# A change to a kernel

A Trainium2 kernel in raw Bass. Each change is traced through the code before it is run; then its result is given, and at the end why.

## The inputs

From the reference program:

~~~python
D_MODEL = 1024
BATCH = 1
SEQ = 512
DEPTH = 2
N_MEM = 256
HEAD_DIM = 64
ROPE_DIM = HEAD_DIM // 4
ROPE_THETA = 500000.0
RMS_EPS = 1e-6
N_TOK_HEADS = 12
N_MEM_HEADS = 4
MIX_WIDTH = (N_TOK_HEADS + N_MEM_HEADS) * HEAD_DIM
MEM_Q = N_MEM_HEADS * HEAD_DIM
D_FF = ((8 * D_MODEL // 3 + 255) // 256) * 256
Q_BLOCK = 128
DSA_KV_RANK = 128
DSA_NOPE = HEAD_DIM - ROPE_DIM
IDX_HEADS = 8
IDX_DIM = 64
DSA_TOPK_MAX = 256
DSA_COLS = [N_TOK_HEADS * HEAD_DIM, DSA_KV_RANK, ROPE_DIM,
            IDX_HEADS * IDX_DIM, IDX_DIM, IDX_HEADS, MEM_Q]
NSA_GROUPS = 2
NSA_HPG = N_TOK_HEADS // NSA_GROUPS
CMP_LEN = 32
CMP_STRIDE = 16
CMP_HIDDEN = 128
SLC_LEN = 64
SLC_TOP_MAX = 16
WIN = 512
NSA_Q_BLOCK = 64
FORCE_SCORE = 1e9
NSA_KV = NSA_GROUPS * HEAD_DIM
NSA_COLS = [N_TOK_HEADS * HEAD_DIM, NSA_KV, NSA_KV, NSA_KV, NSA_KV, NSA_KV, NSA_KV,
            N_TOK_HEADS * 3, MEM_Q]
N_A = (DEPTH + 1) // 2
N_B = DEPTH // 2
N_MIXERS = 2
N_GLA_LAYERS = (DEPTH + 1) // 2
def setup_inputs(seed=0):
    out = dict(first_inputs(seed))
    for name, value in second_inputs(seed + 1).items():
        if name != "x":
            out[name + "_2"] = value
    return out
def setup_inputs(seed=0):
    import zlib
    import numpy as np
    out = dict(_drawn_inputs(seed))
    spreads = {}
    factors = {'mem_norm': 8.0,
     'dsa_ckv_norm': 4.453,
     'nsa_cmp_pos_k': 64.0,
     'gla_b_gate_up_2': 8.0,
     'swa_sinks_2': 8.0,
     'ffn_norm': 3.913,
     'nsa_cmp_pos_v': 5.606,
     'nsa_cmp_k_w1': 4.038,
     'nsa_cmp_k_w2': 3.84}
    for name, (base, spread) in spreads.items():
        noise = np.random.default_rng([zlib.crc32(name.encode()), seed]).standard_normal(out[name].shape)
        drawn = base * np.exp(spread * noise) if base else spread * noise
        out[name] = __import__('jax').numpy.asarray(drawn.astype(out[name].dtype))
    for name, factor in factors.items():
        out[name] = (out[name] * factor).astype(out[name].dtype)
    return out
~~~

## The kernel

This version passes the check below. Parts that the changes do not touch are left out, as marked.

~~~python
import math
from contextlib import ExitStack
import numpy as np
import concourse.bass as bass
from concourse import mybir
F32 = mybir.dt.float32
F32R = mybir.dt.float32r
BF16 = mybir.dt.bfloat16
I32 = mybir.dt.int32
ALU = mybir.AluOpType
ACT = mybir.ActivationFunctionType
AX = mybir.AxisListType
P = 128
SEQ, D, N_MEM, DEPTH = 512, 1024, 256, 2
KT = D // P
TT = SEQ // P
HD, ROPE = 64, 16
TOK_HEADS, MEM_HEADS = 12, 4
RANK, IDX_HEADS, IDX_DIM, TOPK = 128, 8, 64, 128
# ... lines 20 to 22 left out
N_CMP = (SEQ - 32) // 16 + 1
CMP_PAIRS = 16
GLA_HEADS, GLA_CHUNK = 4, 64
N_CHUNK = SEQ // GLA_CHUNK
GATE_NORM = 16.0
SWA_PAIRS = 8
# ... lines 29 to 31 left out
RING = 4
RAW = 2
AHEAD = RING - 1
# ... lines 35 to 38 left out
def plan():
    jobs = [("memsum", 0)]
# ... lines 41 to 48 left out
    for l in range(DEPTH):
        if l == 1:
            for s in ("kc", "vc"):
                jobs += [(f"{s}{g}", 1) for g in range(2)]
            jobs += [(f"ks{g}", 1) for g in range(2)] + [(f"kw{g}", 1) for g in range(2)]
# ... lines 54 to 61 stand in the diff
        jobs += [(f"sum.ffn{l}", 0)]
        jobs += [(f"up{l}.{j}", 1) for j in range(2 * FT)]
# ... lines 64 to 86 left out
JOB, CHUNK, SMALL = {}, {}, {}
# ... lines 88 to 92 left out
N_CHUNKS = _chunks
SUMS = ["mem", "attn0", "ffn0", "attn1", "ffn1", "final", "mixpre0", "mixpost0", "mlppre0", "mlppost0",
        "mixpre1", "mixpost1", "mlppre1", "mlppost1"]
# ... lines 96 to 102 stand in the diff
           [("swa0", 4, 0), ("swa1", 4, 0)]]
def attention_unit(kind, u):
    if kind.startswith("nsa"):
        hh, r = divmod(u, 9)
# ... lines 107 to 110 left out
def attention_stream(eng, passes, begin, pair_of_heads):
    for n, (kind, pairs, pair) in enumerate(passes):
        per = PER_PAIR[kind]
        follow = passes[n + 1] if n + 1 < len(passes) else None
        if n == 0:
            begin(lambda u: (kind, pair, u, 0))
        if pairs > 1:
            with eng.Fori(0, pairs - 1) as i:
                pair_of_heads(per, lambda u: (kind, pair, u, i) if u < per else (kind, pair, u - per, i + 1))
        def at(u):
            if u < per:
                return kind, pair, u, pairs - 1
            return (follow[0], follow[2], u - per, 0) if follow else None
        pair_of_heads(per, at)
# ... lines 125 to 130 left out
def program(nc, A):
    with ExitStack() as ctx:
        def sb(name, shape, dt=F32, where=ctx):
            return where.enter_context(nc.sbuf_tensor(name, shape, dt))
        def sem(name):
            return ctx.enter_context(nc.semaphore(name))
# ... lines 137 to 139 left out
        tmp = sb("tmp", [P, 2, SEQ])
        sq = sb("sq", [P, 2, SEQ])
        sqacc = sb("sqacc", [P, SEQ])
        std = sb("std", [P, SEQ])
        rstd = sb("rstd", [P, SEQ])
# ... lines 145 to 152 left out
        masks_b = sb("masks_b", [P, 2 * P + TT * 32], BF16)
        ident_b = sb("ident_b", [P, P], BF16)
# ... lines 155 to 161 left out
        k_mem = sb("k_mem", [P, DEPTH, 2, N_MEM])
# ... lines 163 to 165 left out
        psum_p = sb("psum_p", [P, 6])
# ... lines 167 to 204 stand in the diff
            k_cmp = sb("k_cmp", [P, 2 * N_CMP], where=s)
            v_cmp = sb("v_cmp", [P, 2, TT * HD + TT], where=s)
# ... lines 207 to 223 stand in the diff
            gv = sb("gv", [P, TT, D], where=s)
# ... lines 225 to 240 left out
        with ExitStack() as s:
            sq_q = sb("sq_q", [P, KT, SEQ], where=s)
            sk = sb("sk", [P, 2, SEQ], where=s)
# ... lines 244 to 250 stand in the diff
            m = sb("m", [P, KT, SEQ], where=s)
        bank = [ctx.enter_context(nc.psum_tensor(f"bank{b}", [P, SEQ], F32)) for b in range(8)]
        score_bank, probT_bank, o_bank = bank[2:4], bank[4:6], bank[6:8]
        consts_in, mem_in, x_in = sem("consts_in"), sem("mem_in"), sem("x_in")
        cmp_in, gla_in, swa_in = sem("cmp_in"), sem("gla_in"), sem("swa_in")
# ... lines 256 to 260 left out
        consts_made = sem("consts_made")
        sq_done, sq_added = sem("sq_done"), sem("sq_added")
        h_made, h_rounded, h_ready = sem("h_made"), sem("h_rounded"), sem("h_ready")
        act_made, act_rounded, act_ready = sem("act_made"), sem("act_rounded"), sem("act_ready")
        x_normed, x_added = sem("x_normed"), sem("x_added")
# ... lines 266 to 272 stand in the diff
        rawmax_ready, sum_ready, rinv_ready, sink_ready = sem("rawmax_ready"), sem("sum_ready"), sem("rinv_ready"), sem("sink_ready")
        oscale_ready = sem("oscale_ready")
        cat_rounded = sem("cat_rounded")
        cmp_built, gelu_done = sem("cmp_built"), sem("gelu_done")
        g_absed, g_logged, g_cummed, g_exped, g_ended, g_gated = (sem("g_absed"), sem("g_logged"), sem("g_cummed"),
# ... lines 278 to 286 left out
        def wait_evacuated(eng, name, later=0):
            n = JOB[name]
            eng.wait_ge(evacuated[n % 2], n // 2 + 1 + later)
# ... lines 290 to 295 left out
        def of(name):
            return bank[JOB[name] % 2]
        ROPES = ["kidx"] + [f"qidx{j}" for j in range(4)] + ["dsa_k"] + [f"q0.{j}" for j in range(6)] + \
                [f"{s}{g}" for s in ("ks", "kw") for g in range(2)] + [f"q1.{j}" for j in range(6)]
        def rope_tile(name):
# ... lines 301 to 307 left out
            if name.startswith("q0."):
# ... lines 309 to 323 stand in the diff
            def load(t, per=0, i=0):
                if per or t >= RAW:
                    sp.wait_ge(lo_ready, t - RAW + 1 + per * i)
                src = A["weights"][t] if not per else \
# ... lines 328 to 331 left out
            loops = (N_CHUNKS - RAW) // RAW
# ... lines 333 to 338 left out
        def _(pool):
            def rest(t, per=0, i=0):
# ... lines 341 to 352 stand in the diff
                if per or n >= 2:
# ... lines 354 to 365 left out
            def column_tile(name, hs=(h_hi, h_lo), n=SEQ, last=True, norm=None):
                t = CHUNK[name]
                bank_free(JOB[name])
                chunk_ready(t)
                for k in range(KT):
                    if norm:
                        normed(norm, k)
                    r = three(of(name)[:, 0:n], slot(t, k), (hs[0][:, k, :], hs[1][:, k, :]), k == 0, last and k == KT - 1)
                if last:
                    r.then_inc(chunks_used, 1)
# ... lines 376 to 394 left out
            def rope(name):
                job = f"rope.{name}"
                bank_free(JOB[job])
                wait_evacuated(pe, name)
                nc.tensor.matmul(of(job)[:, :], perm[:, :], rope_tile(name)[0], start=True, stop=True).then_inc(small_done, 1)
            def index_scores(qt):
                for h in range(IDX_HEADS):
# ... lines 402 to 405 left out
                    nc.tensor.matmul(score_bank[n % 2][:, 0:(qt + 1) * P], qidx[o:o + HD, h // 2, qt * P:(qt + 1) * P],
                                     kidx[o:o + HD, 0:(qt + 1) * P], start=True, stop=True).then_inc(idx_ready, 1)
            def scores(kind, pair, u, i):
# ... lines 409 to 443 stand in the diff
                for n in range(1 if compressed(kind, u) else len(key_tiles(kind, qt, br))):
                    r = nc.tensor.transpose(probT_bank[g % 2][:, n * P:(n + 1) * P], prob[:, g % 2, n * P:(n + 1) * P], ident[:, :])
# ... lines 446 to 452 stand in the diff
                if compressed(kind, u):
# ... lines 454 to 456 left out
                kts = key_tiles(kind, qt, br)
# ... lines 458 to 468 left out
            def attention_begin(at):
                scores(*at(0))
                scores(*at(1))
                transposes(*at(0))
            def pair_of_heads(per, at):
                for u in range(per):
                    if at(u + 2):
                        scores(*at(u + 2))
                    if at(u + 1):
# ... lines 478 to 484 stand in the diff
                    bank_free(JOB[name])
# ... lines 486 to 522 left out
            column_tile("ckv", norm="attn0")
# ... lines 524 to 526 left out
            column_tile("kidx")
# ... lines 528 to 532 left out
            token_tile("widx", width=IDX_HEADS)
            column_tile("dsa_k", last=False)
            pe.wait_ge(ckv_normed, 1)
            nc.tensor.matmul(of("dsa_k")[:, :], w_uk[:, :], ckv_n[:, :], start=False, stop=True).then_inc(chunks_used, 1)
            bank_free(JOB["dsa_v"])
            for a in range(TT):
                r = nc.tensor.matmul(of("dsa_v")[:, a * HD:(a + 1) * HD], ckv_n[:, a * P:(a + 1) * P], w_uv[:, :], start=True, stop=True)
# ... lines 540 to 551 left out
            for j in range(2):
                column_tile(f"qmem0.{j}")
# ... lines 554 to 559 stand in the diff
                    for s_ in ("kc", "vc", "ks", "kw"):
# ... lines 561 to 574 left out
                    wait_evacuated(pe, "cmp_hk")
                    nc.tensor.matmul(of("cmp_k")[:, 0:2 * N_CMP], cmp_w2k[:, :], cmp_hk[:, :], start=True, stop=True).then_inc(small_done, 1)
                    bank_free(JOB["cmp_v"])
                    wait_evacuated(pe, "cmp_hv")
                    for g in range(2):
# ... lines 580 to 597 stand in the diff
                wait_evacuated(pe, f"cat{l}.{KT - 1}")
# ... lines 599 to 660 left out
            for l in range(DEPTH):
                if l == 1:
# ... lines 663 to 667 left out
                    for j in range(KT):
# ... lines 669 to 674 stand in the diff
                    wait_evacuated(pe, f"scat.{KT - 1}")
# ... lines 676 to 685 left out
        def _(act):
# ... lines 687 to 701 left out
            def move(name, out, src=None, func=ACT.Copy, **how):
                product(name)
                nc.scalar.activation(out, of(name)[:, 0:SEQ] if src is None else src, func, **how).then_inc(evacuated[JOB[name] % 2], 1)
# ... lines 705 to 716 left out
            def index_relu(qt):
                n_ = (qt + 1) * P
                for h in range(IDX_HEADS):
                    n = (qt - 1) * IDX_HEADS + h
                    act.wait_ge(idx_ready, n + 1)
# ... lines 722 to 730 stand in the diff
                if compressed(kind, u):
                    nc.scalar.activation(prob[:, g % 2, 0:P], c_shift[:, :, :].rearrange("p a c -> p (a c)"), ACT.Exp).then_inc(probs_ready, 1)
# ... lines 733 to 736 left out
                if kind.startswith("swa"):
                    head = (8 * int(kind[3]) + u // 4) + 2 * i
                    nc.scalar.activation(sinkexp[:, s4:s4 + 1], sinks[:, bass.ds(head, 1)], ACT.Exp,
# ... lines 740 to 746 stand in the diff
                nc.scalar.activation(probT[:, g % 2, 0:n], probT_bank[g % 2][:, 0:n], ACT.Copy).then_inc(probT_ready[g % 2], 1)
            def attention_begin(at):
                exponentials(*at(0))
            def pair_of_heads(per, at):
                for u in range(per):
                    if at(u + 1):
                        exponentials(*at(u + 1))
                    if u % 2 == 0:
                        move_transposed(*at(u))
# ... lines 756 to 843 left out
            move("widx", widx[:, :, :], of("widx")[:, 0:TT * IDX_HEADS].rearrange("p (a n) -> p a n", a=TT),
                 scale=IDX_HEADS ** -0.5 * IDX_DIM ** -0.5)
# ... lines 846 to 857 stand in the diff
            for l in range(DEPTH):
                if l == 1:
# ... lines 860 to 863 left out
                    act.dma_start(cmp_w2k[:, :], A["cmp_w2k"]).then_inc(cmp_in, 16)
                    act.dma_start(cmp_w2v[:, :], A["cmp_w2v"]).then_inc(cmp_in, 16)
                    deviation("sum.attn1")
                    round_norm("attn1", h_hi)
# ... lines 868 to 876 stand in the diff
                    move("cmp_k", k_cmp[:, :], of("cmp_k")[:, 0:2 * N_CMP])
                    product("cmp_v")
                    for a in range(TT):
                        rows = slice(32 * a, 32 * a + 32)
# ... lines 881 to 890 stand in the diff
                    attention_stream(act, STREAMS[1], attention_begin, pair_of_heads)
# ... lines 892 to 951 left out
            for l in range(DEPTH):
                if l == 1:
                    act.dma_start(sv_b[0:1, :], A["sv_b"]).then_inc(swa_in, 16)
                    deviation("sum.mixpre1")
# ... lines 956 to 965 stand in the diff
                    split_ahead(CHUNK[f"mix{l}.{j}"])
# ... lines 967 to 986 left out
        def _(dve):
# ... lines 988 to 1017 left out
            def rope(name):
                raw, out, t = rope_tile(name)
                wait_evacuated(dve, name)
                if ROPES.index(name):
                    dve.wait_ge(roped, ROPES.index(name))
                nc.vector.tensor_tensor(t[:, 0, :], raw, rope_c[:, :], ALU.mult).then_inc(dve_step, 1)
                steps[0] += 1
                job = f"rope.{name}"
                wait_product(dve, job)
                nc.vector.tensor_tensor(t[:, 1, :], of(job)[:, :], rope_s[:, :], ALU.mult).then_inc(evacuated[JOB[job] % 2], 1)
                dve.wait_ge(dve_step, steps[0])
                wait_evacuated(dve, job)
                nc.vector.tensor_tensor(out, t[:, 0, :], t[:, 1, :], ALU.add).then_inc(roped, 1)
# ... lines 1031 to 1045 left out
            def index_top(qt):
                n = (qt + 1) * P
                if qt:
                    for _ in range(TOPK // 8):
                        step(nc.vector.max(top8[:, :], score[:, 0:n]))
                        step(nc.vector.match_replace(score[:, 0:n], top8[:, :], score[:, 0:n], -3e38))
# ... lines 1052 to 1068 stand in the diff
                g, s4 = UNIT0[kind] + pair * per + u, u % (6 if kind.startswith("nsa") else 4)
                dve.wait_ge(scores_ready, g + 1 + per * i)
                if compressed(kind, u):
                    src = score_bank[g % 2][:, 0:P].rearrange("p (a c) -> p a c", a=TT)
# ... lines 1073 to 1079 left out
                src = score_bank[g % 2][:, 0:P * len(key_tiles(kind, qt, br))]
                if kind.startswith("swa"):
# ... lines 1082 to 1084 left out
                    head = 8 * group + u // 4 + 2 * i
                    nc.vector.tensor_tensor(nmax[:, s4:s4 + 1], rawmax[:, s4:s4 + 1], nsinks[:, bass.ds(head, 1)], ALU.min).then_inc(max_ready, 1)
                else:
# ... lines 1088 to 1101 stand in the diff
                if kind.startswith("mem"):
                    c = (TOK_HEADS + 2 * pair + hh) * HD
# ... lines 1104 to 1135 left out
                if nsa:
                    dve.wait_ge(o_done, g + 2 + per * i)
                    nc.vector.scalar_tensor_tensor(o_tok[:, qt, of_head], out[:, 0:HD], factor, o_tok[:, qt, of_head], ALU.mult, ALU.add).then_inc(o_done, 1)
# ... lines 1139 to 1145 stand in the diff
                for u in range(per):
                    if u % 2:
# ... lines 1148 to 1155 stand in the diff
                    name = f"{prefix}.{j}"
                    dve.wait_ge(cat_rounded, KT * n + j + 1)
                    nc.vector.tensor_tensor(h_lo[:, j, :], of(name)[:, :], h_hi[:, j, :].bitcast(F32), ALU.subtract).then_inc(evacuated[JOB[name] % 2], 1)
# ... lines 1159 to 1220 left out
            nc.vector.scalar_tensor_tensor(ckv_n[:, :], ckv[:, :], col("ckv"), rstd[:, :], ALU.mult, ALU.mult).then_inc(ckv_normed, 1)
            index_top(0)
            for name in ROPES[0:6]:
                rope(name)
# ... lines 1225 to 1239 stand in the diff
                    inverse("sum.attn1")
# ... lines 1241 to 1246 left out
                    for c, s_ in enumerate("kv"):
                        for g in range(2):
                            name = f"{s_}c{g}"
                            wait_product(dve, name)
                            src = of(name)
                            for half in range(2):
                                rows = slice(HD * half, HD * half + HD)
# ... lines 1254 to 1257 left out
                                ins = nc.vector.tensor_tensor(out, win, pos, ALU.add)
# ... lines 1259 to 1270 stand in the diff
                for j in range(KT):
# ... lines 1272 to 1335 left out
            for l in range(DEPTH):
                if l == 1:
# ... lines 1338 to 1340 left out
                    for j in range(KT):
# ... lines 1342 to 1349 stand in the diff
                for j in range(KT):
# ... lines 1351 to 1401 left out
    q, ckv, k_rope, q_idx, k_idx, w_idx, q_mem = np.split(w, np.cumsum([768, 128, 16, 512, 64, 8]).tolist(), 1)
# ... lines 1403 to 1447 left out
    same = (a[:, None] // GLA_CHUNK == a[None, :] // GLA_CHUNK) & (a[:, None] <= a[None, :])
# ... lines 1449 to 1453 left out
        for name, src in (("attn", "attn_norm"), ("ffn", "ffn_norm"), ("mem", "mem_norm"), ("mixpre", "ln_mix_pre_2"),
                          ("mixpost", "ln_mix_post_2"), ("mlppre", "ln_mlp_pre_2"), ("mlppost", "ln_mlp_post_2")):
# ... lines 1456 to 1479 left out
def build(nc, arrays):
    A = {n[3:]: nc.dram_tensor(n, a.shape, mybir.dt.from_np(a.dtype), kind="ExternalInput").ap() for n, a in arrays.items()}
    A["out"] = nc.dram_tensor("out", (KT, P, SEQ), F32, kind="ExternalOutput").ap()
# ... lines 1483 to 1491 left out
~~~

## The check

Each version is built for the chip and then run in the instruction-level simulator with its race detector on. The run must end, and the outputs must be finite and agree with the reference within bounds. A version can fail by a data race, a semaphore race, a deadlock, NaN or inf, wrong values, a read of memory that it has not written, or a refusal by the build. The simulator fills memory that was never written with NaN and refuses most reads of bytes that still belong to an earlier tile.

## Change 1, to the kernel above

~~~diff
--- before.py
+++ after.py
@@ -54,8 +54,10 @@
             jobs += [("cmp_hk", 0), ("cmp_hv", 0)]
             jobs += [(f"rope.ks{g}", 0) for g in range(2)] + [(f"rope.kw{g}", 0) for g in range(2)]
             jobs += [("cmp_k", 0), ("cmp_v", 0)]
-            jobs += [(f"q1.{j}", 1) for j in range(6)]
-            jobs += [("vs", 1), ("vw", 1), ("gates", 1)] + [(f"rope.q1.{j}", 0) for j in range(6)]
+            jobs += [("q1.0", 1)]
+            for j in range(1, 6):
+                jobs += [(f"q1.{j}", 1), (f"rope.q1.{j - 1}", 0)]
+            jobs += [("vs", 1), ("rope.q1.5", 0), ("vw", 1), ("gates", 1)]
             jobs += [(f"qmem1.{j}", 1) for j in range(2)]
         jobs += [(f"cat{l}.{j}", 0) for j in range(KT)]
         jobs += [(f"wo{l}.{j}", 1) for j in range(KT)]
@@ -96,7 +98,7 @@
 NORMS = ["mem0", "mem1", "attn0", "ffn0", "attn1", "ffn1", "mixpre0", "mlppre0", "mixpre1", "mlppre1"]
 UNITS = [("dsa", 48), ("mem0", 16), ("nsa0", 54), ("nsa1", 54), ("mem1", 16), ("swa0", 32), ("swa1", 32)]
 UNIT0 = {n: sum(c for _, c in UNITS[:k]) for k, (n, _) in enumerate(UNITS)}
-PAIR0 = {"dsa": 0, "mem0": 6, "nsa0": 8, "nsa1": 11, "mem1": 14, "swa0": 16, "swa1": 20}
+STAGED = {"dsa": 0, "mem0": 12, "nsa0": 16, "nsa1": 22, "mem1": 28, "swa0": 32, "swa1": 40}
 PER_PAIR = {n: 18 if n.startswith("nsa") else 8 for n, _ in UNITS}
 STREAMS = [[("dsa", 6, 0), ("mem0", 1, 0), ("mem0", 1, 1)],
            [("nsa0", 3, 0), ("nsa1", 3, 0), ("mem1", 1, 0), ("mem1", 1, 1)],
@@ -167,38 +169,39 @@
         sinkexp = sb("sinkexp", [P, 6])
         rinv = sb("rinv", [P, 6])
         oscale = sb("oscale", [P, 6])
-        def attention_memory(where, n):
-            return (sb(f"qs{n}", [P, SEQ], where=where), sb(f"prob{n}", [P, 2, SEQ], where=where),
-                    sb(f"probT{n}", [P, 2, SEQ], where=where), sb(f"o_tok{n}", [P, TT, D], where=where))
+        prob, probT = tmp, sq
+        q_plain, q_pos0 = std, rstd
         with ExitStack() as s:
             memx = sb("memx", [P, KT, N_MEM], where=s)
             mem_hi = [sb(f"mem_hi{l}", [P, KT, N_MEM], F32R, s) for l in range(DEPTH)]
             mem_lo = [sb(f"mem_lo{l}", [P, KT, N_MEM], F32R, s) for l in range(DEPTH)]
         with ExitStack() as s:
-            q0 = sb("q0", [P, 6, SEQ], where=s)
+            q_dsa = sb("q_dsa", [P, TOK_HEADS, SEQ], F32R, s)
+            k_dsa = [sb(f"k_dsa_{part}", [P, SEQ], F32R, s) for part in ("hi", "lo")]
+            dsa_v = sb("dsa_v", [P, TT, HD], where=s)
+            dsa_mask = sb("dsa_mask", [P, TT, SEQ], BF16, s)
             qmem0 = sb("qmem0", [P, 2, SEQ], where=s)
-            ckv = sb("ckv", [P, SEQ], where=s)
-            ckv_n = sb("ckv_n", [P, SEQ], where=s)
-            dsa_k = sb("dsa_k", [P, SEQ], where=s)
-            qidx = sb("qidx", [P, 4, SEQ], where=s)
-            kidx = sb("kidx", [P, SEQ], where=s)
-            widx = sb("widx", [P, TT, IDX_HEADS], where=s)
-            dsa_v = sb("dsa_v", [P, TT, HD], where=s)
-            score = sb("score", [P, SEQ], where=s)
-            top8 = sb("top8", [P, 8], where=s)
-            relu_l = sb("relu_l", [P, 2, SEQ], where=s)
-            dsa_mask = sb("dsa_mask", [P, TT, SEQ], BF16, s)
-            rope_t0 = sb("rope_t0", [P, 2, SEQ], where=s)
-            qs0, prob0, probT0, o_tok0 = attention_memory(s, 0)
+            with ExitStack() as s2:
+                q0 = sb("q0", [P, 6, SEQ], where=s2)
+                ckv = sb("ckv", [P, SEQ], where=s2)
+                ckv_n = sb("ckv_n", [P, SEQ], where=s2)
+                dsa_k = sb("dsa_k", [P, SEQ], where=s2)
+                qidx = sb("qidx", [P, 4, SEQ], where=s2)
+                kidx = sb("kidx", [P, SEQ], where=s2)
+                widx = sb("widx", [P, TT, IDX_HEADS], where=s2)
+                score = sb("score", [P, SEQ], where=s2)
+                top8 = sb("top8", [P, 8], where=s2)
+                relu_l = sb("relu_l", [P, 2, SEQ], where=s2)
+                rope_t0 = sb("rope_t0", [P, 2, SEQ], where=s2)
+            q_stage0 = sb("q_stage0", [P, 2, SEQ], F32R, s)
+            o_tok0 = sb("o_tok0", [P, TT, D], where=s)
         with ExitStack() as s:
             act_hi = sb("act_hi", [P, FT, SEQ], F32R, s)
             act_lo = sb("act_lo", [P, FT, SEQ], F32R, s)
         with ExitStack() as s:
             q1 = sb("q1", [P, 6, SEQ], where=s)
-            q1r = sb("q1r", [P, 6, SEQ], where=s)
             qmem1 = sb("qmem1", [P, 2, SEQ], where=s)
-            ks = sb("ks", [P, 2, SEQ], where=s)
-            kw = sb("kw", [P, 2, SEQ], where=s)
+            k_nsa = [sb(f"k_nsa_{part}", [P, 4, SEQ], F32R, s) for part in ("hi", "lo")]
             vs = sb("vs", [P, TT, P], where=s)
             vw = sb("vw", [P, TT, P], where=s)
             gates = sb("gates", [P, TT, 3 * TOK_HEADS], where=s)
@@ -207,17 +210,21 @@
             c_max = sb("c_max", [P, TT, 1], where=s)
             c_shift = sb("c_shift", [P, TT, 32], where=s)
             c_scale = sb("c_scale", [P, TT, 1], where=s)
-            rope_t1 = sb("rope_t1", [P, 2, SEQ], where=s)
-            qr1 = sb("qr1", [P, SEQ], where=s)
+            cmp_hk = sb("cmp_hk", [P, 2 * N_CMP], where=s)
+            cmp_hv = sb("cmp_hv", [P, 2, TT, 32], where=s)
+            cmp_w2k = sb("cmp_w2k", [P, P], where=s)
+            cmp_w2v = sb("cmp_w2v", [P, HD], where=s)
+            cmp_pos = [sb(f"cmp_pos{c}", [P, CMP_PAIRS], where=s) for c in "kv"]
+            with ExitStack() as s2:
+                q1r = sb("q1r", [P, 2, SEQ], where=s2)
+                k_raw = sb("k_raw", [P, 4, SEQ], where=s2)
+                rope_t1 = sb("rope_t1", [P, 2, SEQ], where=s2)
+            q_stage1 = sb("q_stage1", [P, 2, SEQ], F32R, s)
+            o_tok1 = sb("o_tok1", [P, TT, D], where=s)
             with ExitStack() as s2:
                 cmp_w1 = [sb(f"cmp_w1{c}", [P, CMP_PAIRS, P], where=s2) for c in "kv"]
-                cmp_w2k = sb("cmp_w2k", [P, P], where=s2)
-                cmp_w2v = sb("cmp_w2v", [P, HD], where=s2)
-                cmp_pos = [sb(f"cmp_pos{c}", [P, CMP_PAIRS], where=s2) for c in "kv"]
                 cmp_x = [sb(f"cmp_x{c}", [P, CMP_PAIRS, 2, N_CMP], where=s2) for c in "kv"]
-                cmp_hk = sb("cmp_hk", [P, 2 * N_CMP], where=s2)
-                cmp_hv = sb("cmp_hv", [P, 2, TT, 32], where=s2)
-            qs1, prob1, probT1, o_tok1 = attention_memory(s, 1)
+            q_nsa = sb("q_nsa", [P, TOK_HEADS, SEQ], F32R, s)
         with ExitStack() as s:
             gq = sb("gq", [P, 4, SEQ], where=s)
             gk = sb("gk", [P, 4, SEQ], where=s)
@@ -244,7 +251,10 @@
             sv = sb("sv", [P, TT, P], where=s)
             sv_b = sb("sv_b", [1, P], where=s)
             one_row = sb("one_row", [1, P], where=s)
-            qs2, prob2, probT2, o_tok2 = attention_memory(s, 2)
+            k_swa = [sb(f"k_swa_{part}", [P, 2, SEQ], F32R, s) for part in ("hi", "lo")]
+            q_swa = sb("q_swa", [P, 2 * SWA_PAIRS, SEQ], F32R, s)
+            q_stage2 = sb("q_stage2", [P, 2, SEQ], F32R, s)
+            o_tok2 = sb("o_tok2", [P, TT, D], where=s)
         with ExitStack() as s:
             mact_hi = sb("mact_hi", [P, HALF_FT, SEQ], F32R, s)
             mact_lo = sb("mact_lo", [P, HALF_FT, SEQ], F32R, s)
@@ -266,7 +276,8 @@
         ckv_normed, roped = sem("ckv_normed"), sem("roped")
         idx_ready, idx_relu, idx_added, idx_chain = sem("idx_ready"), sem("idx_relu"), sem("idx_added"), sem("idx_chain")
         dsa_masked = sem("dsa_masked")
-        q_staged = sem("q_staged")
+        q_staged, pos0_staged = sem("q_staged"), sem("pos0_staged")
+        q_rounded, q_split, k_rounded, k_split = sem("q_rounded"), sem("q_split"), sem("k_rounded"), sem("k_split")
         scores_ready, max_ready, probs_ready = sem("scores_ready"), sem("max_ready"), sem("probs_ready")
         transposed, pv_done, o_done = sem("transposed"), sem("pv_done"), sem("o_done")
         probT_ready = [sem("probT_ready0"), sem("probT_ready1")]
@@ -309,15 +320,20 @@
                 t = q0[:, int(name[3]), :]
                 return t, t, rope_t0
             if name.startswith("q1."):
-                return q1[:, int(name[3]), :], q1r[:, int(name[3]), :], rope_t1
-            t = (ks if name[1] == "s" else kw)[:, int(name[2]), :]
+                return q1[:, int(name[3]), :], q1r[:, int(name[3]) % 2, :], rope_t1
+            t = k_raw[:, 2 * (name[1] == "w") + int(name[2]), :]
             return t, t, rope_t1
-        def attention(kind):
-            if kind in ("dsa", "mem0"):
-                return qs0, prob0, probT0, o_tok0
-            if kind in ("nsa0", "nsa1", "mem1"):
-                return qs1, prob1, probT1, o_tok1
-            return qs2, prob2, probT2, o_tok2
+        def output_of(kind):
+            return {"dsa": o_tok0, "mem0": o_tok0, "nsa0": o_tok1, "nsa1": o_tok1, "mem1": o_tok1}.get(kind, o_tok2)
+        def split_queries(kind):
+            return {"dsa": (q_dsa, 0, 0), "nsa0": (q_nsa, 0, 6), "nsa1": (q_nsa, 6, 6), "swa0": (q_swa, 0, 12), "swa1": (q_swa, 8, 12)}[kind]
+        def staged(kind):
+            return {"d": q_stage0, "n": q_stage1, "s": q_stage2}[kind[0]]
+        def both_heads(kind, j, tile):
+            q = split_queries(kind)[0]
+            for hh in range(2):
+                rows, others = slice(HD * hh, HD * hh + HD), slice(HD - HD * hh, P - HD * hh)
+                yield tile[rows, :], q[rows, 2 * j + hh, :], q[others, 2 * j + hh, :]
         block = ctx.enter_context(nc.Block())
         @block.sync
         def _(sp):
@@ -341,12 +357,53 @@
                 pool.wait_ge(hi_ready, t + 1 + per * i)
                 nc.gpsimd.tensor_tensor(w_lo[:, t % RING, :], w_raw[:, t % RAW, :],
                                         w_hi[:, t % RING, :].bitcast(F32), ALU.subtract).then_inc(lo_ready, 1)
-            loops = N_CHUNKS // RING
-            with pool.Fori(0, loops) as i:
-                for u in range(RING):
-                    rest(u, RING, i)
-            for t in range(loops * RING, N_CHUNKS):
-                rest(t)
+            def rests(t, end):
+                while t < end and t % RING:
+                    rest(t)
+                    t += 1
+                loops = (end - t) // RING
+                if loops:
+                    with pool.Fori(0, loops) as i:
+                        for u in range(RING):
+                            rest(t + u, RING, i)
+                for t in range(t + loops * RING, end):
+                    rest(t)
+            def stage(hh, kind, pair, u, i):
+                rows = slice(HD * hh, HD * hh + HD)
+                before = STAGED[kind] + 2 * pair + hh + 2 * i
+                if not isinstance(before, int) or before:
+                    pool.wait_ge(q_staged, before)
+                if kind.startswith("mem"):
+                    src = (qmem0 if kind == "mem0" else qmem1)[rows, pair, :]
+                    nc.gpsimd.tensor_copy(q_plain[rows, :], src).then_inc(q_staged, 1)
+                    return
+                if kind.startswith("nsa"):
+                    src = q1[rows, bass.ds(i + 3 * int(kind[3]), 1), :].rearrange("p a n -> p (a n)")
+                    nc.gpsimd.tensor_copy(q_pos0[rows, :], src).then_inc(pos0_staged, 1)
+                    pool.wait_ge(pos0_staged, 6 * int(kind[3]) + hh + 1 + 2 * i)
+                q, head, _ = split_queries(kind)
+                src = q[:, bass.ds(head + hh + 2 * i, 1), :].rearrange("p a n -> p (a n)")
+                nc.gpsimd.tensor_copy(staged(kind)[:, hh, :], src).then_inc(q_staged, 1)
+            def attention_begin(at):
+                for hh in range(2):
+                    stage(hh, *at(0))
+            def pair_of_heads(per, at):
+                for hh in range(2):
+                    if at(per):
+                        kind, pair, u, i = at((hh + 1) * per // 2 - 1)
+                        pool.wait_ge(scores_ready, UNIT0[kind] + pair * per + u + 1 + per * i)
+                        stage(hh, *at(per))
+            start = 0
+            for passes, after, heads, last in ((STREAMS[0], "wo0.0", 12, "qmem0.1"), (STREAMS[1], "wo1.0", 24, "qmem1.1"),
+                                               (STREAMS[2], "mix1.0", 40, None)):
+                rests(start, CHUNK[after] + AHEAD)
+                start = CHUNK[after] + AHEAD
+                pool.wait_ge(q_split, heads)
+                if last:
+                    for name in (last[:-1] + "0", last):
+                        wait_evacuated(pool, name)
+                attention_stream(pool, passes, attention_begin, pair_of_heads)
+            rests(start, N_CHUNKS)
         @block.tensor
         def _(pe):
             def bank_free(n, per=0, i=0):
@@ -409,35 +466,37 @@
                 hh, qt, br = attention_unit(kind, u)
                 per, o, l = PER_PAIR[kind], HD * hh, int(kind[3]) if kind[3:] else 0
                 g = UNIT0[kind] + pair * per + u
-                out, qs = score_bank[g % 2], attention(kind)[0]
-                if u == 0:
-                    pe.wait_ge(q_staged, PAIR0[kind] + pair + 1 + i)
+                out = score_bank[g % 2]
+                if u % (per // 2) == 0:
+                    pe.wait_ge(q_staged, STAGED[kind] + 2 * pair + hh + 1 + 2 * i)
                 pe.wait_ge(probs_ready, g + 1 + per * i)
                 if compressed(kind, u):
                     nc.tensor.matmul(out[:, 0:P], ident_b[:, :], masks_b[:, 2 * P:3 * P], start=True, stop=False)
                     for a in range(TT):
-                        r = nc.tensor.matmul(out[:, 32 * a:32 * a + N_CMP], qr1[o:o + HD, a * P:(a + 1) * P],
+                        r = nc.tensor.matmul(out[:, 32 * a:32 * a + N_CMP], q_pos0[o:o + HD, a * P:(a + 1) * P],
                                              k_cmp[o:o + HD, l * N_CMP:(l + 1) * N_CMP], start=False, stop=a == TT - 1)
                     r.then_inc(scores_ready, 1)
                     return
                 kts = key_tiles(kind, qt, br)
                 n = len(kts) * P
+                if kind.startswith("mem"):
+                    nc.tensor.matmul(out[:, 0:n], q_plain[o:o + HD, qt * P:(qt + 1) * P], k_mem[o:o + HD, l, pair, :],
+                                     start=True, stop=True).then_inc(scores_ready, 1)
+                    return
+                q = staged(kind)[:, hh, qt * P:(qt + 1) * P]
                 if kind == "dsa":
-                    k, mask = dsa_k[o:o + HD, 0:n], dsa_mask[:, qt, 0:n]
-                elif kind.startswith("mem"):
-                    k, mask = k_mem[o:o + HD, l, pair, :], None
+                    ks, mask = [k[:, 0:n] for k in k_dsa], dsa_mask[:, qt, 0:n]
                 elif kind.startswith("swa"):
-                    k, mask = sk[o:o + HD, l, kts[0] * P:(qt + 1) * P], masks_b[:, 2 * P - n:2 * P]
+                    ks, mask = [k[:, l, kts[0] * P:(qt + 1) * P] for k in k_swa], masks_b[:, 2 * P - n:2 * P]
                 else:
-                    k, mask = (ks if br == 1 else kw)[o:o + HD, l, 0:n], masks_b[:, P:2 * P]
-                r = nc.tensor.matmul(out[:, 0:n], qs[o:o + HD, qt * P:(qt + 1) * P], k, start=True, stop=mask is None)
-                if mask is not None:
-                    m0 = n - P if kind.startswith("nsa") else 0
-                    r = nc.tensor.matmul(out[:, m0:n], ident_b[:, :], mask, start=False, stop=True)
-                r.then_inc(scores_ready, 1)
+                    ks, mask = [k[:, 2 * (br - 1) + l, 0:n] for k in k_nsa], masks_b[:, P:2 * P]
+                for part, k in enumerate(ks):
+                    nc.tensor.matmul(out[:, 0:n], q, k, start=part == 0, stop=False)
+                m0 = n - P if kind.startswith("nsa") else 0
+                nc.tensor.matmul(out[:, m0:n], ident_b[:, :], mask, start=False, stop=True).then_inc(scores_ready, 1)
             def transposes(kind, pair, u, i):
                 _, qt, br = attention_unit(kind, u)
-                per, prob = PER_PAIR[kind], attention(kind)[1]
+                per = PER_PAIR[kind]
                 g = UNIT0[kind] + pair * per + u
                 pe.wait_ge(probs_ready, g + 3 + per * i)
                 pe.wait_ge(probT_ready[g % 2], g // 2 + 1 + per // 2 * i)
@@ -446,7 +505,7 @@
                 r.then_inc(transposed, 1)
             def values(kind, pair, u, i):
                 hh, qt, br = attention_unit(kind, u)
-                per, probT, l = PER_PAIR[kind], attention(kind)[2], int(kind[3]) if kind[3:] else 0
+                per, l = PER_PAIR[kind], int(kind[3]) if kind[3:] else 0
                 g = UNIT0[kind] + pair * per + u
                 pe.wait_ge(probT_ready[g % 2], g // 2 + 2 + per // 2 * i)
                 pe.wait_ge(o_done, g + 1 + per * i)
@@ -478,7 +537,7 @@
                         transposes(*at(u + 1))
                     values(*at(u))
             def concat(prefix, kind, units):
-                _, _, _, o_tok = attention(kind)
+                o_tok = output_of(kind)
                 pe.wait_ge(o_done, 2 + units)
                 for j in range(KT):
                     name = f"{prefix}.{j}"
@@ -554,6 +613,8 @@
             pe.wait_ge(roped, 12)
             pe.wait_ge(dsa_masked, TT)
             wait_evacuated(pe, "dsa_v")
+            pe.wait_ge(q_split, 12)
+            pe.wait_ge(k_split, 1)
             attention_stream(pe, STREAMS[0], attention_begin, pair_of_heads)
             for l in range(DEPTH):
                 if l == 1:
@@ -580,18 +641,21 @@
                         r = nc.tensor.matmul(of("cmp_v")[:, g * HD:(g + 1) * HD], cmp_hv[:, g, :, :].rearrange("p a c -> p (a c)"),
                                              cmp_w2v[:, :], start=True, stop=True)
                     r.then_inc(small_done, 1)
-                    for j in range(6):
+                    column_tile("q1.0")
+                    for j in range(1, 6):
                         column_tile(f"q1.{j}")
+                        rope(f"q1.{j - 1}")
                     token_tile("vs")
+                    rope("q1.5")
                     token_tile("vw")
                     token_tile("gates", width=3 * TOK_HEADS)
-                    for j in range(6):
-                        rope(f"q1.{j}")
                     for j in range(2):
                         column_tile(f"qmem1.{j}")
                     pe.wait_ge(roped, len(ROPES))
                     for name in ("cmp_k", "cmp_v", "vs", "vw"):
                         wait_evacuated(pe, name)
+                    pe.wait_ge(q_split, 24)
+                    pe.wait_ge(k_split, 5)
                     attention_stream(pe, STREAMS[1], attention_begin, pair_of_heads)
                 concat(f"cat{l}", f"mem{l}", UNIT0[f"mem{l}"] + 16)
                 wait_evacuated(pe, f"cat{l}.{KT - 2}")
@@ -669,6 +733,8 @@
                         column_tile(f"sq{j}")
                     for name in ("sk0", "sk1", "sv"):
                         wait_evacuated(pe, name)
+                    pe.wait_ge(q_split, 40)
+                    pe.wait_ge(k_split, 7)
                     attention_stream(pe, STREAMS[2], attention_begin, pair_of_heads)
                     concat("scat", "swa1", UNIT0["swa1"] + 32)
                     wait_evacuated(pe, f"scat.{KT - 2}")
@@ -722,9 +788,12 @@
                     if n >= 2:
                         act.wait_ge(idx_added, n - 1)
                     nc.scalar.activation(relu_l[:, n % 2, 0:n_], score_bank[n % 2][:, 0:n_], ACT.Relu).then_inc(idx_relu, 1)
+            def round_queries(kind, j, tile):
+                for part, hi, _ in both_heads(kind, j, tile):
+                    nc.scalar.activation(hi, part, ACT.Copy).then_inc(q_rounded, 1)
             def exponentials(kind, pair, u, i):
                 _, qt, br = attention_unit(kind, u)
-                per, prob = PER_PAIR[kind], attention(kind)[1]
+                per = PER_PAIR[kind]
                 g, s4 = UNIT0[kind] + pair * per + u, u % (6 if kind.startswith("nsa") else 4)
                 act.wait_ge(max_ready, g + 1 + per * i)
                 act.wait_ge(transposed, g + 1 + per * i)
@@ -740,7 +809,7 @@
                                          bias=nmax[:, s4:s4 + 1]).then_inc(sink_ready, 1)
             def move_transposed(kind, pair, u, i):
                 _, qt, br = attention_unit(kind, u)
-                per, probT = PER_PAIR[kind], attention(kind)[2]
+                per = PER_PAIR[kind]
                 g, n = UNIT0[kind] + pair * per + u, P if compressed(kind, u) else P * len(key_tiles(kind, qt, br))
                 act.wait_ge(transposed, g + 3 + per * i)
                 act.wait_ge(pv_done, g + 1 + per * i)
@@ -846,12 +915,17 @@
             move("dsa_k", dsa_k[:, :])
             move("dsa_v", dsa_v[:, :, :], of("dsa_v")[:, 0:TT * HD].rearrange("p (a n) -> p a n", a=TT))
             index_relu(1)
+            act.wait_ge(roped, 6)
+            nc.scalar.activation(k_dsa[0][:, :], dsa_k[:, :], ACT.Copy).then_inc(k_rounded, 1)
             for j in range(3):
                 move(f"q0.{j}", q0[:, j, :], scale=SCALE)
             index_relu(2)
             for j in range(3, 6):
                 move(f"q0.{j}", q0[:, j, :], scale=SCALE)
             index_relu(3)
+            for j in range(6):
+                act.wait_ge(roped, 7 + j)
+                round_queries("dsa", j, q0[:, j, :])
             for j in range(2):
                 move(f"qmem0.{j}", qmem0[:, j, :], scale=SCALE)
             attention_stream(act, STREAMS[0], attention_begin, pair_of_heads)
@@ -868,9 +942,9 @@
                     for name in ("kc0", "kc1", "vc0", "vc1"):
                         split_ahead(CHUNK[name])
                     for g in range(2):
-                        move(f"ks{g}", ks[:, g, :])
+                        move(f"ks{g}", k_raw[:, g, :])
                     for g in range(2):
-                        move(f"kw{g}", kw[:, g, :])
+                        move(f"kw{g}", k_raw[:, 2 + g, :])
                     move("cmp_hk", cmp_hk[:, :], of("cmp_hk")[:, 0:2 * N_CMP], ACT.Gelu_apprx_tanh)
                     hidden = of("cmp_hv")[:, 0:2 * N_CMP].rearrange("p (g c) -> p g c", g=2)
                     move("cmp_hv", cmp_hv[:, :, :, 0:N_CMP], hidden.unsqueeze(2).to_broadcast([P, 2, TT, N_CMP]), ACT.Gelu_apprx_tanh)
@@ -881,10 +955,20 @@
                         r = nc.scalar.activation(v_cmp[rows, :, a * HD:(a + 1) * HD],
                                                  of("cmp_v")[rows, 0:2 * HD].rearrange("p (g n) -> p g n", g=2), ACT.Copy)
                     r.then_inc(evacuated[JOB["cmp_v"] % 2], 1)
+                    for n in range(4):
+                        act.wait_ge(roped, 13 + n)
+                        nc.scalar.activation(k_nsa[0][:, n, :], k_raw[:, n, :], ACT.Copy).then_inc(k_rounded, 1)
+                    def round_rotated(j):
+                        act.wait_ge(roped, 17 + j)
+                        round_queries("nsa0", j, q1r[:, j % 2, :])
                     for j in range(6):
                         move(f"q1.{j}", q1[:, j, :], scale=SCALE)
-                    for name, dst in (("vs", vs), ("vw", vw)):
-                        move(name, dst[:, :, :], of(name)[:, :].rearrange("p (a n) -> p a n", a=TT))
+                        if j >= 2:
+                            round_rotated(j - 2)
+                    move("vs", vs[:, :, :], of("vs")[:, :].rearrange("p (a n) -> p a n", a=TT))
+                    round_rotated(4)
+                    move("vw", vw[:, :, :], of("vw")[:, :].rearrange("p (a n) -> p a n", a=TT))
+                    round_rotated(5)
                     move("gates", gates[:, :, :], of("gates")[:, 0:TT * 3 * TOK_HEADS].rearrange("p (a n) -> p a n", a=TT), ACT.Sigmoid)
                     for j in range(2):
                         move(f"qmem1.{j}", qmem1[:, j, :], scale=SCALE)
@@ -956,10 +1040,13 @@
                     round_norm("mixpre1", h_hi)
                     for g in range(2):
                         move(f"sk{g}", sk[:, g, :], func=ACT.Identity, bias=col(f"swa_bk{g}"))
+                        wait_evacuated(act, f"sk{g}")
+                        nc.scalar.activation(k_swa[0][:, g, :], sk[:, g, :], ACT.Copy).then_inc(k_rounded, 1)
                     move("sv", sv[:, :, :], of("sv")[:, :].rearrange("p (a n) -> p a n", a=TT))
                     for j in range(KT):
                         split_ahead(CHUNK[f"sq{j}"])
                         wait_evacuated(act, f"sq{j}")
+                        round_queries("swa0", j, sq_q[:, j, :])
                     attention_stream(act, STREAMS[2], attention_begin, pair_of_heads)
                     concat("scat", 2)
                 for j in range(KT):
@@ -1052,17 +1139,13 @@
                     nc.vector.tensor_scalar(dsa_mask[:, qt, 0:n], score[:, 0:n], -2e38, NEG, ALU.is_gt, ALU.mult).then_inc(dsa_masked, 1)
                 else:
                     nc.vector.tensor_copy(dsa_mask[:, 0, 0:P], masks[:, P:2 * P]).then_inc(dsa_masked, 1)
-            def stage(kind, pair, u, i):
-                per, qs = PER_PAIR[kind], attention(kind)[0]
-                dve.wait_ge(scores_ready, UNIT0[kind] + pair * per + per * i)
-                if kind.startswith("mem"):
-                    nc.vector.tensor_copy(qs[:, :], (qmem0 if kind == "mem0" else qmem1)[:, pair, :]).then_inc(q_staged, 1)
-                    return
-                src = {"dsa": q0, "nsa": q1r, "swa": sq_q}[kind[0:3]]
-                j = bass.ds(i + {"dsa": 0, "nsa0": 0, "nsa1": 3, "swa0": 0, "swa1": 4}[kind], 1)
-                if kind.startswith("nsa"):
-                    nc.vector.tensor_copy(qr1[:, :], q1[:, j, :].rearrange("p a n -> p (a n)"))
-                nc.vector.tensor_copy(qs[:, :], src[:, j, :].rearrange("p a n -> p (a n)")).then_inc(q_staged, 1)
+            def rest_of_queries(kind, j, tile):
+                dve.wait_ge(q_rounded, 2 * (split_queries(kind)[2] + j) + 2)
+                for part, hi, lo in both_heads(kind, j, tile):
+                    nc.vector.tensor_tensor(lo, part, hi.bitcast(F32), ALU.subtract).then_inc(q_split, 1)
+            def rest_of_keys(n, raw, hi, lo):
+                dve.wait_ge(k_rounded, n + 1)
+                nc.vector.tensor_tensor(lo, raw, hi.bitcast(F32), ALU.subtract).then_inc(k_split, 1)
             def maximum(kind, pair, u, i):
                 _, qt, br = attention_unit(kind, u)
                 per, group = PER_PAIR[kind], int(kind[3]) if kind[3:] else 0
@@ -1088,14 +1171,14 @@
                     nc.vector.tensor_reduce(nmax[:, s4:s4 + 1], src, AX.X, ALU.max, negate=True).then_inc(max_ready, 1)
             def move_transposed(kind, pair, u, i):
                 _, qt, br = attention_unit(kind, u)
-                per, probT = PER_PAIR[kind], attention(kind)[2]
+                per = PER_PAIR[kind]
                 g, n = UNIT0[kind] + pair * per + u, P if compressed(kind, u) else P * len(key_tiles(kind, qt, br))
                 dve.wait_ge(transposed, g + 3 + per * i)
                 dve.wait_ge(pv_done, g + 1 + per * i)
                 nc.vector.tensor_copy(probT[:, g % 2, 0:n], probT_bank[g % 2][:, 0:n]).then_inc(probT_ready[g % 2], 1)
             def output(kind, pair, u, i):
                 hh, qt, br = attention_unit(kind, u)
-                per, o_tok, group = PER_PAIR[kind], attention(kind)[3], int(kind[3]) if kind[3:] else 0
+                per, o_tok, group = PER_PAIR[kind], output_of(kind), int(kind[3]) if kind[3:] else 0
                 g, s4 = UNIT0[kind] + pair * per + u, u % (6 if kind.startswith("nsa") else 4)
                 nsa, swa = kind.startswith("nsa"), kind.startswith("swa")
                 out = o_bank[g % 2]
@@ -1139,7 +1222,6 @@
                 else:
                     nc.vector.tensor_scalar(o_tok[:, qt, of_head], out[:, 0:HD], factor, None, ALU.mult).then_inc(o_done, 1)
             def attention_begin(at):
-                stage(*at(0))
                 maximum(*at(0))
                 maximum(*at(1))
             def pair_of_heads(per, at):
@@ -1148,8 +1230,6 @@
                         move_transposed(*at(u))
                     if at(u + 2):
                         maximum(*at(u + 2))
-                    if u == per - 3 and at(per):
-                        stage(*at(per))
                     output(*at(u))
             def concat(prefix, n):
                 for j in range(KT):
@@ -1225,15 +1305,17 @@
             wait_evacuated(dve, "widx")
             index_mask(1)
             index_top(1)
+            rest_of_keys(0, dsa_k[:, :], k_dsa[0][:, :], k_dsa[1][:, :])
             index_mask(2)
             index_top(2)
             index_mask(3)
-            for name in ROPES[6:12]:
-                rope(name)
+            for j in range(6):
+                rope(f"q0.{j}")
+                if j:
+                    rest_of_queries("dsa", j - 1, q0[:, j - 1, :])
+            rest_of_queries("dsa", 5, q0[:, 5, :])
             index_top(3)
             dve.wait_ge(roped, 12)
-            for j in range(2):
-                wait_evacuated(dve, f"qmem0.{j}")
             attention_stream(dve, STREAMS[0], attention_begin, pair_of_heads)
             for l in range(DEPTH):
                 if l == 1:
@@ -1259,12 +1341,17 @@
                                 ins.then_inc(cmp_built, 1)
                             dve.wait_ge(cmp_built, 4 * c + 2 * g + 2)
                             dve.sem_inc(evacuated[JOB[name] % 2], 1)
-                    for name in ROPES[12:]:
+                    for name in ROPES[12:16]:
                         rope(name)
+                    for n in range(4):
+                        rest_of_keys(1 + n, k_raw[:, n, :], k_nsa[0][:, n, :], k_nsa[1][:, n, :])
+                    for j in range(6):
+                        rope(f"q1.{j}")
+                        if j:
+                            rest_of_queries("nsa0", j - 1, q1r[:, (j - 1) % 2, :])
+                    rest_of_queries("nsa0", 5, q1r[:, 5 % 2, :])
                     wait_evacuated(dve, "gates")
                     dve.wait_ge(roped, len(ROPES))
-                    for j in range(2):
-                        wait_evacuated(dve, f"qmem1.{j}")
                     attention_stream(dve, STREAMS[1], attention_begin, pair_of_heads)
                 concat(f"cat{l}", l)
                 zero_sum(f"ffn{l}")
@@ -1342,8 +1429,12 @@
                         name = f"sq{j}"
                         wait_product(dve, name)
                         nc.vector.tensor_scalar(sq_q[:, j, :], of(name)[:, :], col("swa_b_q", j), SCALE, ALU.add, ALU.mult).then_inc(evacuated[JOB[name] % 2], 1)
+                        if j < 2:
+                            rest_of_keys(5 + j, sk[:, j, :], k_swa[0][:, j, :], k_swa[1][:, j, :])
+                        else:
+                            rest_of_queries("swa0", j - 2, sq_q[:, j - 2, :])
                     for j in (KT - 2, KT - 1):
-                        wait_evacuated(dve, f"sq{j}")
+                        rest_of_queries("swa0", j, sq_q[:, j, :])
                     attention_stream(dve, STREAMS[2], attention_begin, pair_of_heads)
                     concat("scat", 2)
                 zero_sum(f"mixpost{l}")
~~~

### Trace

1. Hunks in order.
 - plan: the layer-1 jobs `q1.*` and `rope.q1.*` interleave, so bank parity changes.
 - `STAGED` replaces `PAIR0`.
 - Memory: `prob`/`probT` become `tmp`/`sq`; `q_plain`/`q_pos0` become `std`/`rstd`. New F32R tiles are `q_dsa`, `k_dsa`, `k_nsa`, `q_nsa`, `k_swa`, `q_swa` and `q_stage0..2`. `o_tok` and `q_stage` overlay the inner scopes.
 - Semaphores: `pos0_staged`, `q_rounded`, `q_split`, `k_rounded`, `k_split`.
 - Pool: `rests` is segmented and staging moves here from DVE.
 - PE: scores become two F32R matmuls plus the mask.
 - ACT rounds; DVE writes the residuals.

2. Space. Layer-0 scope: 24+4+1+4+4 KiB, then the inner 38 KiB, about 75. NSA: 12+4+16+2+2+about 5, then 20, then 24, about 85. SWA: 16+4+2+1+8+32+4+16 = 83. `act_hi` and `act_lo` have FT = 22, so 44+44 = 88 KiB in a scope that already fits. No new peak appears.

3. Values. `both_heads` for hh=0 puts hi in rows 0:64 and lo in rows 64:128; for hh=1, `others` is slice(0, 64). All 128 rows of every head are written. The matmul contracts all 128 rows against `k_hi`, then `k_lo`, giving (q_hi+q_lo)(k_hi+k_lo) if both key halves are equal. The old code read `dsa_k[o:o+HD]`, `ks[o:o+HD, l]` and `sk[o:o+HD, l]` for either head of a pair under one shared KV head, so the halves are copies. Flags are start on part 0 and stop on the mask. The residual subtraction reads both inputs from one start quadrant and only its output is shifted, so the VectorE two-quadrant hang condition in the Trainium skill (VectorE: DVE Perf Modes) does not arise.

4. Counts. `q_rounded`: dsa 12, nsa 24, swa 40; `rest_of_queries` waits 2*(0+j)+2, 2*(6+j)+2, 2*(12+j)+2. `k_rounded` waits are 1, 2..5 and 6..7; PE waits `k_split` 1, 5, 7. `q_staged`: dsa 12, mem0 16, nsa0 22, nsa1 28, mem1 32, swa0 40, matching `STAGED`. `pos0_staged` in nsa1 starts at 6+1, after six copies in nsa0.

5. Staging reuse: may Pool overwrite `q_stage[:, 0]` while PE reads it? For dsa pair i, Pool waits `scores_ready` at unit 3 (count 4+8i), the last hh=0 unit, then writes. For hh=1 it waits 8+8i. PE issues scores(7) in trip u=5 and asks for the next pair at u=6, so neither side blocks the other. For nsa the units are 8 and 17, with counts 9 and 18. The final trip follows to mem0 through `at(per)`. The `q_pos0` copy precedes a `pos0_staged` wait, so `q_staged` covers it. `q_plain` rows follow the same waits.

6. Overlay in layer 0. `q_stage0` lies on the first 4 KiB of `q0`. Pool waits `q_split` 12; each residual waited for ACT's `q_rounded`, and each rope waited for PE's product, so all three readers of `q0` are finished. `o_tok0` spans the rest of `q0`, `ckv`, `ckv_n`, `dsa_k` and 2 KiB of `qidx`. DVE writes it after `pv_done`, behind PE's index scores and `dsa_v` matmuls; the Trainium skill (TensorE: Matmul & The Clock Gate) states that MATMULs complete in program order. ACT's read of `dsa_k` closed with `k_rounded`.

7. Overlay in layer 1. `q_stage1` is exactly `q1r` (4 KiB) and is closed by `q_split` 24. `o_tok1` lies over `k_raw` and `rope_t1`, whose last readers are DVE itself and ACT behind `k_rounded` 5. `q_nsa` lies on `cmp_w1`/`cmp_x`: ACT's first write follows `move("cmp_hk")` and `move("cmp_hv")`, hence PE's last reads.

8. `q1r` has two slots. `rope("q1.2")` writes slot 0 after `rest_of_queries("nsa0", 0)`, which waited `q_rounded` 14, so ACT's read is over too. `rope("q1.5")` rewrites slot 1 after residual 3. No data race here.

9. Could the interleaved jobs deadlock? Let q1.0 be job a: the q1.j for j≥1 are a+1, a+3, ..., a+9; ropes are a+2, ..., a+12; vs a+11, vw a+13, gates a+14. PE issues precisely this order. ACT moves q1.0..q1.2, then needs `roped` 17; PE reaches rope 0 right after q1.1, and q1.0's evacuation frees its bank. DVE at j=1 needs rope 1, which follows q1.2. Last: `round_rotated(4)` needs rope 4, issued before vs; `round_rotated(5)` needs rope 5, issued before vw. Each bank waits for its job two back, so the shared `evacuated` counts stay ordered. Everything advances.

10. Layer-0 order: ACT now awaits `roped` 12 before moving qmem0. Would PE need qmem0's bank before its q0 ropes? PE's qmem0 tiles are followed directly by `pe.wait_ge(roped, 12)`, so the q0 ropes precede them. ACT's `roped` 6 wait sits after `index_relu(1)`, while DVE ropes the first six before `index_mask(1)`. No cycle.

11. Pool stalls its weight work during a stream. `rests` ends at exclusive CHUNK[wo0.0]+3, so chunks up to wo+2 are made. Chunk wo+2 needs the slot of wo-2, which is qmem0.0, used before the stream. With AHEAD 3, ACT's split at qmem0.1 (wo-1) reaches wo+2, before its stream. The same holds for qmem1.1 and sq7. Nothing inside a stream asks for more. Each loop trip of `rests` advances by RING chunks, so the static slots hold.

12. SWA: DVE trip j≥2 awaits rounding j-2, and ACT rounds after `wait_evacuated(act, f"sq{j}")`, which also orders DVE's own write before its residual read. Keys: ACT waits `sk{g}` evacuated, rounds, then DVE subtracts in trips 0 and 1. Heads are 0..15, and swa1 starts at 8.

13. Reuse of `tmp`/`sq`/`std`/`rstd`: ACT's first exponential waits DVE's `max_ready`, after DVE's norm work. Pool's copies wait `q_split`, behind DVE's last `rstd` use. After the stream, the next norm sits behind concat and wo products, themselves behind PE's reads. Some norm helper lines are left out; the printed ones show no use inside a stream.

14. Removed DVE waits: the `scores_ready` wait and two qmem waits guarded `stage` only; Pool now holds equivalents, including `wait_evacuated(pool, name)`.

15. Moved DMA target: `cmp_w2k` now lands near 41.5 KB, inside old `act_hi` (0 to 45,056); previously it lay inside `act_lo`. The wait before the DMA is in the left-out lines. PE reads both halves to the end of the last down tile, so a wait on that tile would serve both, but this stays unproved.

16. Weighing: no fault follows from the printed lines. The riskiest new access is Pool's write of `q_stage0` over `q0`, closed by `pool.wait_ge(q_split, heads)`. The remaining doubt is the moved DMA target and the hidden scratch users. The forecast is a pass.

Verdict before the run: it passes the check (chance of passing: 77 in 100).

### Result

The version passed the check.

## Why change 1 passed

A near version failed with a data race:

~~~text
RaceCondition: Serialization hazard (Pool instruction with Q7 core 4 reading SBUF partitions 64-79 then Pool instruction with Q7 core 0 reading SBUF partitions 64-79): the earlier instruction is Pool instruction #150 and engine Pool is only synchronized with Pool instructions through #146 when the current instruction issues; two Q7 cores both reading, or both writing, the same 16 SBUF partitions at the same time can corrupt data and hang the Pool engine (seen on trn2 hardware). Make the Pool engine wait for the earlier instruction's completion before it issues the current one.
Earlier instruction:
[cut]
~~~

From that version to this one:

~~~diff
--- before.py
+++ after.py
@@ -277,5 +277,5 @@
         idx_ready, idx_relu, idx_added, idx_chain = sem("idx_ready"), sem("idx_relu"), sem("idx_added"), sem("idx_chain")
         dsa_masked = sem("dsa_masked")
-        q_staged = sem("q_staged")
+        q_staged, pos0_staged = sem("q_staged"), sem("pos0_staged")
         q_rounded, q_split, k_rounded, k_split = sem("q_rounded"), sem("q_split"), sem("k_rounded"), sem("k_split")
         scores_ready, max_ready, probs_ready = sem("scores_ready"), sem("max_ready"), sem("probs_ready")
@@ -371,4 +371,7 @@
             def stage(hh, kind, pair, u, i):
                 rows = slice(HD * hh, HD * hh + HD)
+                before = STAGED[kind] + 2 * pair + hh + 2 * i
+                if not isinstance(before, int) or before:
+                    pool.wait_ge(q_staged, before)
                 if kind.startswith("mem"):
                     src = (qmem0 if kind == "mem0" else qmem1)[rows, pair, :]
@@ -377,5 +380,6 @@
                 if kind.startswith("nsa"):
                     src = q1[rows, bass.ds(i + 3 * int(kind[3]), 1), :].rearrange("p a n -> p (a n)")
-                    nc.gpsimd.tensor_copy(q_pos0[rows, :], src)
+                    nc.gpsimd.tensor_copy(q_pos0[rows, :], src).then_inc(pos0_staged, 1)
+                    pool.wait_ge(pos0_staged, 6 * int(kind[3]) + hh + 1 + 2 * i)
                 q, head, _ = split_queries(kind)
                 src = q[:, bass.ds(head + hh + 2 * i, 1), :].rearrange("p a n -> p (a n)")
~~~

The easiest place to break is Pool's `stage`. It mixes copies of `rows` (for hh=1, partitions 64:128) with copies of all 128 partitions. Q7 cores count from the operand's start partition, so core 0 reads 64-79 in the first kind and core 4 reads them in the second. The rule for two reads comes from the message. The Trainium skill's GPSIMD page adds that consecutive Pool instructions are no barrier between cores, though its stated case is a stale read.

The near version lacked three things: the `pool.wait_ge(q_staged, before)` line, the increment on the `q_pos0` copy, and the `pos0_staged` wait. Its message has core 4 first, then core 0. The likely pair is the hh=0 full copy of `q_nsa` at the nsa0 start, followed at once by the hh=1 copy from `q1[rows, ...]`. The message does not name the pair.

Here hh=1 waits for `q_staged` 16+0+1 = 17, the completion of that full copy. The reverse order, a half copy and then the full copy, is closed by `pool.wait_ge(pos0_staged, 6 * int(kind[3]) + hh + 1 + 2 * i)`: 1 to 6 in nsa0, 7 to 12 in nsa1. The simulator pass proves nothing further about the chip.

The trace in hindsight. The forecast was right, but the trace never raised the Q7 core overlap. Step 5 came nearest: it treated the `pos0_staged` wait only as making `q_staged` cover the `q_pos0` copy, and step 16 called the `q_stage0` overlay the riskiest access. Step 14's list is incomplete: "Removed DVE waits: the `scores_ready` wait and two qmem waits" omits the removed `wait_evacuated(dve, f"sq{j}")`. For the residual reads, `q_rounded` takes its place, as step 12 shows. The other recounted numbers hold, among them the `STAGED` totals and job positions a to a+14. Steps 11, 13 and 15 leaned on left-out helpers or waits. The pass settles, for the simulator, the doubts over the moved `cmp_w2k` DMA and the scratch reuse.

To carry over. When copies move to Pool and their operands start at different partitions, work out, for each copy and every earlier Pool instruction that Pool is not yet synchronized with, which Q7 core touches each 16 partitions. Where two cores meet, look for a wait on the earlier instruction's completion, even if both only read.
